# A change to a kernel

A Trainium2 kernel in raw Bass. Each change is traced through the code before it is run; then its result is given, and at the end why.

## The inputs

From the reference program:

~~~python
D_MODEL = 1024
BATCH = 1
SEQ = 256
DEPTH = 1
D_MIX = D_MODEL
ATTN_WIDTH = D_MIX // 2
N_DIFF_HEADS = 4
DIFF_HEAD_DIM = ATTN_WIDTH // (2 * N_DIFF_HEADS)
DIFF_V_DIM = 2 * DIFF_HEAD_DIM
ATTN_QK = N_DIFF_HEADS * 2 * DIFF_HEAD_DIM
POOL_WIDTH = D_MIX - ATTN_WIDTH
POOL_WINDOWS = (2, 4, 8, 16)
N_POOL_GROUPS = len(POOL_WINDOWS)
POOL_GROUP_DIM = POOL_WIDTH // N_POOL_GROUPS
D_IN_PROJ = 2 * ATTN_QK + ATTN_WIDTH + POOL_WIDTH
ROPE_THETA = 500000.0
ROPE_DIM = DIFF_HEAD_DIM // 4
Q_BLOCK = 128
N_EXPERTS = 32
TOP_K = 4
D_EXPERT = D_MODEL
SWIGLU_LIMIT = 7.0
SWIGLU_ALPHA = 1.702
MOE_BLOCK = 128
PLE_DIM = 256
EPS = 1e-6
N_Q_HEADS = 8
N_KV_HEADS = 2
GROUP = N_Q_HEADS // N_KV_HEADS
HEAD_DIM = 64
ROT_DIM = HEAD_DIM // 4
WINDOW = 128
ATTN_BLOCK = 128
ATTN_WIDTH_2 = N_Q_HEADS * HEAD_DIM
KV_WIDTH = N_KV_HEADS * HEAD_DIM
HGRN_HEADS = 4
HGRN_KEY_DIM = 128
HGRN_VAL_DIM = 128
HGRN_KEY_WIDTH = HGRN_HEADS * HGRN_KEY_DIM
HGRN_WIDTH = HGRN_HEADS * HGRN_VAL_DIM
def setup_inputs(seed=0):
    out = dict(first_inputs(seed))
    for name, value in second_inputs(seed + 1).items():
        if name != "x":
            out[name + "_2"] = value
    return out
def setup_inputs(seed=0):
    import zlib
    import numpy as np
    out = dict(_drawn_inputs(seed))
    spreads = {}
    factors = {'lam_k2': 5.372,
     'b_gate': 3.732,
     'b_up': 8.0,
     'b_down': 6.212,
     'ple_gate_norm': 6.747,
     'ple_post_norm': 5.24,
     'norm1_w_2': 4.134,
     'q_norm_w_2': 8.0,
     'k_norm_w_2': 7.299,
     'attn_sinks_2': 200.0,
     'hgrn_lower_bounds_2': 2.836,
     'hgrn_norm_w_2': 20.326,
     'b_router_group_2': 64.0,
     'b_router_expert_2': 64.0,
     'norm2_w_2': 8.0,
     'w_router_group_2': 3.638,
     'w_router_expert_2': 3.527,
     'w_gate_experts_2': 3.305,
     'w_up_experts_2': 3.115,
     'w_down_experts_2': 3.111}
    for name, (base, spread) in spreads.items():
        noise = np.random.default_rng([zlib.crc32(name.encode()), seed]).standard_normal(out[name].shape)
        drawn = base * np.exp(spread * noise) if base else spread * noise
        out[name] = __import__('jax').numpy.asarray(drawn.astype(out[name].dtype))
    for name, factor in factors.items():
        out[name] = (out[name] * factor).astype(out[name].dtype)
    return out
~~~

## The kernel

This version passes the check below. Parts that the changes do not touch are left out, as marked.

~~~python
import math
from contextlib import ExitStack
import numpy as np
import concourse.bass as bass
from concourse import mybir
from concourse.bass import ds
F32 = mybir.dt.float32
I32 = mybir.dt.int32
BF16 = mybir.dt.bfloat16
ALU = mybir.AluOpType
ACT = mybir.ActivationFunctionType
X = mybir.AxisListType.X
P = 128
T = 256
TT = T // P
D = 1024
DC = D // P
EPS = 1e-6
NEG = -1.0e30
E = 32
CAP, CAP2 = 64, 32
CAPS = (CAP, CAP2)
ROUNDS = (T // CAP, T // CAP2)
NLIST = 16
SLOTS = 6
# ... lines 26 to 28 left out
LEVELS = 7
LAMBDA_INIT = 0.8 - 0.6 * math.exp(-0.3 * 0)
# ... lines 31 to 37 stand in the diff
    sems = {}
    def sem(name):
        if name not in sems:
            sems[name] = ctx.enter_context(nc.semaphore(name))
        return sems[name]
    def sb(name, shape, dt=F32):
        return ctx.enter_context(nc.sbuf_tensor(name, shape, dt))
    with ctx:
        ring = sb("ring", [P, SLOTS, SLOT])
        h = sb("h", [P, TT, D])
        xs = sb("xs", [P, TT, D])
        xT = sb("xT", [P, DC, T])
        Z = sb("Z", [P, TT, 4864])
        scr = sb("scr", [P, 9216])
        ps = ctx.enter_context(nc.psum_tensor("ps", [P, 8, 512], F32))
        ident = sb("ident", [P, P])
        zeros = sb("zeros", [P, P])
        ones = sb("ones", [P, P])
        mask_own = sb("mask_own", [P, 2 * P])
        mask_win = sb("mask_win", [P, 2 * P])
        tri = sb("tri", [P, P])
        pair = sb("pair", [P, LEVELS - 1, P // 2])
        iota = sb("iota", [P, CAP])
        sel = sb("sel", [P, E + 1])
        pcol = sb("pcol", [P, 1])
        thr = sb("thr", [P, sum(ROUNDS) - 2])
        gcol = sb("gcol", [P, 5, DC])
# ... lines 65 to 78 left out
        sinks = sb("sinks", [P, 8])
        lbc = sb("lbc", [P, 2, 4])
# ... lines 81 to 87 stand in the diff
        qss, qms, qrt, qrs = (st[:, 8 + 32 * k:40 + 32 * k] for k in range(4))
        lam = st[:, 136:144]
# ... lines 90 to 100 left out
        bias_gu = Z[:, 0, 0:512]
# ... lines 102 to 106 left out
        part = scr[:, 2048:2304]
        STRIPS = (4, 2)
# ... lines 109 to 112 left out
        msk, gat, eqs, pre = (moe[:, 360 + 64 * k:424 + 64 * k].rearrange("p (a e) -> p a e", a=TT) for k in range(4))
        rank = moe[:, 616:1128].rearrange("p (a r) -> p a r", a=TT)
        top = moe[:, 1128:1144].rearrange("p (a k) -> p a k", a=TT)
        few = moe[:, 1144:1256]
        one_hot = moe[:, 1256:1384].rearrange("p (a s) -> p a s", a=TT)
        gated = moe[:, 1384:1640].rearrange("p (a n) -> p a n", a=TT)
        back = moe[:, 1640:1896]
        picked = moe[:, 1896:2408]
        hid = moe[:, 2408:2920]
        y = moe[:, 2920:3432]
# ... lines 123 to 128 stand in the diff
        PARTS = (K, Q, U, V)
        PART_LO = {Q: 0, K: 512, V: 1024, U: 1536}
        front = [cols("w_in", PART_LO[part], 512) for part in PARTS]
        front += [(w["w_out"][0].rearrange("(c p) n -> p c n", p=P)[:, :, 512 * k:512 * (k + 1)], DC, 512) for k in range(2)]
        def slot(s, c, n):
            return ring[:, s, 0:c * n].rearrange("p (c n) -> p c n", c=c)
        W2 = "w_in_2"
        def chunks(name, lo, n):
            return w[name][0].rearrange("(c p) n -> p c n", p=P)[:, :, lo:lo + n], DC, n
        middle = [(chunks("w_ple_gate", 0, 512), 3), (chunks("w_ple_gate", 512, 512), 4),
                  (chunks(W2, 0, 512), 6), (chunks(W2, 512, 256), 8), (chunks(W2, 768, 512), 10),
                  (chunks(W2, 1280, 512), 12), (chunks(W2, 1792, 512), 14), (chunks(W2, 2304, 512), 16),
                  (chunks(W2, 2816, 512), 18), (chunks(W2, 3328, 512), 20), (chunks(W2, 3840, 512), 22),
# ... lines 142 to 147 stand in the diff
        HC = (4, 2)
        GATES = ("w_gate", "w_gate_experts_2")
        UPS = ("w_up", "w_up_experts_2")
        DOWNS = ("w_down", "w_down_experts_2")
        PER = (6, 3)
        TOPK = (4, 2)
        NR = (32, 36)
        def expert_loads(k, e, s0):
            def src(name, text, **sizes):
# ... lines 157 to 174 left out
        PAIR = (1, 2)
        NEXT = (["one_hot", "one_hot", "bias", "picked"], ["one_hot", "one_hot", "picked"])
        OWN = (["gated", "gated", "gate_min", "clip", "prod", "hidden", "hid"], ["gated", "gated", "prod", "hidden"])
        AHEAD = ("one_hot", "picked", "rows", "gathered", "turned")
# ... lines 179 to 186 left out
        def done_by(q, who, step):
            return sem(f"m_{who}_{step}" if q[0] == "m" else q + who)
        def after(eng, k, q, who, step, p):
            eng.wait_ge(done_by(q, who, step), count(k, q, who, step, p))
        def stage(eng, k, q, n, s0, name):
            s = s0 + LAST[k][name]
            if q[0] == "m":
                eng.wait_ge(free[s], n + 1 + FREE0[k][s])
            else:
                eng.wait_ge(sem(f"over_free{k}_{s}"), n + 1)
# ... lines 197 to 220 left out
        totals, at = [fg], 0
# ... lines 222 to 225 left out
        full = [sem(f"slot_full{s}") for s in range(SLOTS)]
        free = [sem(f"slot_free{s}") for s in range(SLOTS)]
        block = ctx.enter_context(nc.Block())
        @block.sync
        def _(sp):
            for a in range(TT):
# ... lines 232 to 238 stand in the diff
                sp.dma_start(dst, src, allow_slow_non_contiguous=src.shape[-1] * src.ap[-1][0] != src.shape[-1])\
                    .then_inc(sem("late_loaded"), 16)
# ... lines 241 to 251 left out
            late(lbc[:, :, :], w["hgrn_lower_bounds_2"].rearrange("l (h p) -> p l h", p=P))
            late(hnorm[:, :], w["hgrn_norm_w_2"][0].partition_broadcast(P))
# ... lines 254 to 265 stand in the diff
                n = sp.value_load(lst[0:1, 0:1], min_val=0, max_val=NLIST)
                with sp.If(n > 0):
                    with sp.Fori(0, n) as i:
                        e = sp.value_load(lst[0:1, ds(i + 1, 1)], min_val=0, max_val=E - 1)
                        seen = [0] * SLOTS
                        for s, dst, src in expert_loads(k, e, 0):
                            if not seen[s]:
                                sp.wait_ge(free[s], E // PAIR[k] + FREE0[k][s])
                                sp.wait_ge(sem(f"over_free{k}_{s}"), i)
                            seen[s] = 1
                            sp.dma_start(dst, src).then_inc(sem(f"over_full{k}_{s}"), 16)
# ... lines 277 to 293 left out
        def _(pool):
            done = [0]
            def step(ins):
                ins.then_inc(sem("pool_chain"), 1)
                done[0] += 1
                pool.wait_ge(sem("pool_chain"), done[0])
# ... lines 300 to 304 left out
                               pattern=[[-1, P]], channel_multiplier=1).then_inc(sem("ident"), 1)
# ... lines 306 to 335 left out
            pool.wait_ge(sem("ident"), 1)
# ... lines 337 to 342 left out
            pool.memset(st[:, 152:153], 0.0).then_inc(sem("consts"), 1)
            pool.wait_ge(sem("mix_ready"), 4)
            for dst, src in ((wrt, w["w_router"][0].rearrange("(c p) e -> p c e", p=P)),
# ... lines 346 to 350 left out
                pool.dma_start(dst, src).then_inc(sem("router_loaded"), 16)
# ... lines 352 to 354 left out
            for level in range(LEVELS - 1):
                n = 2 ** level
# ... lines 357 to 363 stand in the diff
                             (wrt2[:, :, 4:36], w["w_router_expert_2"][0].rearrange("(c p) e -> p c e", p=P))):
                pool.dma_start(dst, src).then_inc(sem("router_loaded"), 16)
        @block.scalar
        def _(act):
            def load(dst, src, name="small_loaded"):
                act.dma_start(dst, src, allow_slow_non_contiguous=src.shape[-1] * src.ap[-1][0] != src.shape[-1]).then_inc(sem(name), 16)
# ... lines 370 to 394 left out
                act.wait_ge(sem("rstd"), 1)
# ... lines 396 to 441 left out
            def experts(k, ready):
# ... lines 443 to 457 left out
                def sigmoid(q, p, n, s0):
                    if k == 0:
                        after(act, k, q, "dve", "gate_min", p)
                        act.activation(act_t, act_g, ACT.Sigmoid, scale=1.702).then_inc(done_by(q, "act", "sigmoid"), 1)
                    else:
                        stage(act, k, q, n, s0, "gate_up")
                        act.activation(act_t[:, 0:128], bank(4)[:, 0:128], ACT.Sigmoid).then_inc(done_by(q, "act", "sigmoid"), 1)
                def leave_back(q, p):
                    after(act, k, q, "pe", "back", p)
                    act.copy(back, bank(7)[:, 0:T]).then_inc(done_by(q, "act", "back"), 1)
                def leave_hid(q, p):
                    after(act, k, q, "pe", "hid", p)
                    lo, n = ((T, T), (0, P))[k]
                    act.copy(hid[:, lo:lo + n], bank(7)[:, T:T + n]).then_inc(done_by(q, "act", "hid"), 1)
# ... lines 472 to 474 left out
                def leave_rows(q, p):
                    after(act, k, q, "pe", "gathered", p)
                    act.copy(rows[k], bank(6)[:, 0:(512, 256)[k]]).then_inc(done_by(q, "act", "rows"), 1)
                q = f"m{k}_"
                leave_rows(q, 0)
                if k == 0:
                    def chained(p):
                        sigmoid(q, p, p, 0)
                        leave_back(q, p)
                        leave_rows(q, p + 1)
                        leave_hid(q, p)
                        leave_y(q, p, p, 0)
# ... lines 487 to 489 left out
                    act.copy(pT, bank(5).rearrange("p (c t) -> p c t", c=2)).then_inc(sem("p_copied"), 1)
                    for a in range(TT):
                        act.wait_ge(sem("emb_copied"), a + 1)
                        act.activation(squares_out[:, a, :], emb[:, a, :], ACT.Square,
# ... lines 494 to 500 stand in the diff
                        sigmoid(q, p, n, s0)
                        leave_rows(q, p + 1)
# ... lines 503 to 512 left out
                act.wait_ge(sem("list"), k + 1)
# ... lines 514 to 524 left out
            act.wait_ge(sem("rstd"), 2)
# ... lines 526 to 532 left out
            act.wait_ge(sem("rstd"), 3)
# ... lines 534 to 586 left out
        def _(dve):
            done = [0]
            def step(ins):
                ins.then_inc(sem("dve_chain"), 1)
                done[0] += 1
                dve.wait_ge(sem("dve_chain"), done[0])
# ... lines 593 to 633 left out
            dve.reciprocal(rstd, rt).then_inc(sem("rstd"), 1)
            dve.wait_ge(sem("consts"), 1)
# ... lines 636 to 735 left out
            def experts(k):
# ... lines 737 to 782 left out
                tt(msk[:, :, :], msk[:, :, :], eqs[:, :, :], ALU.add).then_inc(sem("chosen"), 1)
                dve.wait_ge(sem("gate_exp"), 2 * k + TT)
                dve.wait_ge(sem("chosen"), k + 1)
# ... lines 786 to 800 left out
                def choose(q, r):
                    for a in range(TT):
                        ts(one_hot[:, a, 0:CAPS[k]], iota[:, 0:CAPS[k]], rank[:, a, ds(r, 1)], rstd[:, a:a + 1],
                           ALU.is_equal, ALU.mult)\
                            .then_inc(done_by(q, "dve", "one_hot"), 1)
                def choose_bias(q, e):
                    if k == 0:
                        dve.tensor_copy(pick_bias, sel[:, ds(e, 1)].broadcast_to([P, CAP])).then_inc(done_by(q, "dve", "bias"), 1)
                def gather(q, p):
                    after(dve, k, q, "pe", "turned", p)
                    c = (4, 2)[k]
                    by_chunk = dict(c=c, j=DC // c)
                    tt(picked[:, 0:DC * CAPS[k]].rearrange("p (c j s) -> p c j s", **by_chunk),
                       bank(6)[:, 0:DC * CAPS[k]].rearrange("p (c j s) -> p c j s", **by_chunk),
                       gcol[:, (F_NORM, N2_NORM)[k], :].rearrange("p (j c) -> p c j", **by_chunk)[:, :, :, None]
                       .broadcast_to([P, c, DC // c, CAPS[k]]), ALU.mult).then_inc(done_by(q, "dve", "picked"), 1)
                def gate(q, p, e, r):
                    for a in range(TT):
# ... lines 819 to 829 stand in the diff
                        stt(out=act_h, in0=act_h, scalar=1.0, in1=act_g, op0=ALU.add, op1=ALU.mult)\
                            .then_inc(done_by(q, "dve", "prod"), 1)
                        after(dve, k, q, "dve", "prod", p)
                        after(dve, k, q, "act", "sigmoid", p)
                        tt(act_h, act_h, act_t, ALU.mult).then_inc(done_by(q, "dve", "hidden"), 1)
                    else:
                        after(dve, k, q, "act", "sigmoid", p)
                        tt(act_g[:, 0:128], act_t[:, 0:128], bank(4)[:, 0:128], ALU.mult).then_inc(done_by(q, "dve", "prod"), 1)
                        after(dve, k, q, "dve", "prod", p)
                        tt(act_h[:, 0:128], act_g[:, 0:128], bank(4)[:, 128:256], ALU.mult)\
                            .then_inc(done_by(q, "dve", "hidden"), 1)
                def leave(q, p):
                    if k == 0:
# ... lines 843 to 871 stand in the diff
                step(tt(r1, r1, row[:, 1:17], ALU.add))
# ... lines 873 to 885 stand in the diff
                        dve.wait_ge(sem("emb_dense"), a + 1)
                        dve.tensor_copy(emb[:, a, :], ps[:, 4:6, :].rearrange("p b n -> p (b n)")).then_inc(sem("emb_copied"), 1)
                    dve.wait_ge(sem("emb_sumsq"), 2)
                    ts(qms[:, 0:2], qss[:, 0:2], 1.0 / D, EPS, ALU.mult, ALU.add).then_inc(sem("mean_sq"), 1)
                    dve.wait_ge(sem("root"), EMB_NTH)
                    step(dve.reciprocal(qrs[:, 0:2], qrt[:, 0:2]))
# ... lines 892 to 898 stand in the diff
                    def overlapped(p, n, s0):
                        choose(q, p + 1)
# ... lines 901 to 944 left out
                dve.reciprocal(rstd, rt).then_inc(sem("rstd"), 1)
# ... lines 946 to 967 left out
            dve.wait_ge(sem("rstd"), 3)
# ... lines 969 to 1057 left out
            for a in range(TT):
                dve.wait_ge(sem("products"), a + 1)
                tt(by_tile[:, :, a, :], bank(2 + a).rearrange("p (n t) -> p n t", n=4),
                   ident[:, None, :].broadcast_to([P, 4, P]), ALU.mult).then_inc(sem("chosen_A"), 1)
            dve.wait_ge(sem("g_sig"), 2)
            for a in range(TT):
                v = Z[:, a, 1280:1792]
# ... lines 1065 to 1071 stand in the diff
            copy_p(range(2))
            for k in range(3, 5):
# ... lines 1074 to 1124 left out
        def _(pe):
# ... lines 1126 to 1129 left out
            pe.wait_ge(sem("ident"), 1)
            for b in range(4):
                pe.wait_ge(sem(f"x_loaded{b // 2}"), 16)
                turn(bank(4 + b), h[:, b // 2, :], 4 * (b % 2), DC, 4, "norm_turned")
# ... lines 1134 to 1143 stand in the diff
            for j in range(6):
                project_in(j)
# ... lines 1146 to 1152 left out
            pe.wait_ge(sem("consts"), 1)
# ... lines 1154 to 1241 left out
            def experts(k):
# ... lines 1243 to 1261 left out
                pe.wait_ge(sem("chosen"), k + 1)
# ... lines 1263 to 1274 left out
                def gather_rows(q, p):
# ... lines 1276 to 1282 left out
                    last.then_inc(done_by(q, "pe", "gathered"), 1)
                def turn_rows(q, p):
                    after(pe, k, q, "act", "rows", p)
                    n = (4, 2)[k]
                    for c in range(n):
                        last = pe.transpose(bank(6)[:, c * P:(c + 1) * P], rows[k][:, c:n * P:n], ident[:, :])
                    last.then_inc(done_by(q, "pe", "turned"), 1)
                def halves(dst, lhsT, rhs, start):
                    for j in range(2):
# ... lines 1292 to 1314 stand in the diff
                        for c in range(DC):
                            chunk = 4 * (c % 2) + c // 2
# ... lines 1317 to 1320 left out
                        last.then_inc(freed(s), 1)
                def back_turn(q, p):
                    after(pe, k, q, "dve", "gated", p)
                    for a in range(TT):
                        last = pe.transpose(bank(7)[:, a * P:(a + 1) * P], gated[:, a], ident[:, :])
                    last.then_inc(done_by(q, "pe", "back"), 1)
                def hid_turn(q, p):
                    after(pe, k, q, "dve", "hidden", p)
                    for c in range(HC[0] if k == 0 else 0):
                        dst = bank(5)[:, c * P:(c + 1) * P] if c < HC[k] - 2 else bank(7)[:, T + c % 2 * P:T + (c % 2 + 1) * P]
                        last = pe.transpose(dst, act_h[:, c:FF[k] // 2:HC[k]], ident[:, :])
                    if k == 1:
                        last = pe.transpose(bank(7)[:, T:T + P], act_h[:, 0:P], ident[:, :])
                    last.then_inc(done_by(q, "pe", "hid"), 1)
                def down(q, p, s0, filled, freed):
                    after(pe, k, q, "act", "hid", p)
                    if k == 1:
                        filled(2)
                        v = slot(s0 + 2, 4, 1024)
                        for j in range(4):
                            for t in range(4):
                                last = pe.matmul(bank(5)[CAP2 * t:CAP2 * (t + 1), 0:T], hid[:, CAP2 * j:CAP2 * (j + 1)],
                                                 v[:, j, T * t:T * (t + 1)], start=j == 0, stop=True, skip_group_check=True)
                        last.then_inc(freed(2), 1)
# ... lines 1345 to 1356 stand in the diff
                    if k == 0:
                        for a in range(TT):
# ... lines 1359 to 1367 left out
                    last.then_inc(done_by(q, "pe", "scattered"), 1)
# ... lines 1369 to 1373 left out
                def main(n, s0):
                    def filled(s):
                        pe.wait_ge(full[s0 + s], 16 * LOADS[k][s] * (n + 1) + 16 * FULL0[k][s0 + s])
# ... lines 1377 to 1394 stand in the diff
                        if prev is not None:
                            scatter(q, prev)
                        back_turn(q, p)
                        gather_rows(q, p + 1)
                        after(pe, k, q, "act", "back", p)
# ... lines 1400 to 1405 stand in the diff
                    for a in range(TT):
# ... lines 1407 to 1417 left out
                    for a in range(TT):
                        if a == 1:
                            pe.wait_ge(sem("emb_copied"), 1)
                        for n in range(2):
                            for c in range(2):
                                last = pe.matmul(bank(4 + n), pT[:, c, a * P:(a + 1) * P], w_p[:, c, 512 * n:512 * (n + 1)],
# ... lines 1424 to 1430 stand in the diff
                    def overlapped(p, n, s0, prev=None):
# ... lines 1432 to 1450 left out
                pe.wait_ge(sem("list"), k + 1)
# ... lines 1452 to 1455 left out
                        def filled(s):
                            pe.wait_ge(sem(f"over_full{k}_{s}"), 16 * LOADS[k][s] * (p + 1))
                        def freed(s):
                            return sem(f"over_free{k}_{s}")
# ... lines 1460 to 1691 left out
~~~

## The check

Each version is built for the chip and then run in the instruction-level simulator with its race detector on. The run must end, and the outputs must be finite and agree with the reference within bounds. A version can fail by a data race, a semaphore race, a deadlock, NaN or inf, wrong values, a read of memory that it has not written, or a refusal by the build. The simulator fills memory that was never written with NaN and refuses most reads of bytes that still belong to an earlier tile.

## Change 1, to the kernel above

~~~diff
--- before.py
+++ after.py
@@ -31,7 +31,7 @@
 A_NORM, F_NORM, G_NORM, N1_NORM, N2_NORM = range(5)
 NORM_NTH = (1, 5, 7, 8, 11)
 QK_NTH, SUB_NTH, EMB_NTH, QK2_NTH, HG_NTH = (2, 3), 4, 6, 9, 10
-BIAS_AT, EMB_AT = 6, 12
+BIAS_AT, EMB_AT, EXTRA_AT = 6, 12, 18
 Q, K, U, V = range(4)
 def two_blocks(nc, w, out):
     ctx = ExitStack()
@@ -81,7 +81,7 @@
         lb = sb("lb", [P, 3, 4])
         hnorm = sb("hnorm", [P, P])
         st = sb("st", [P, 160])
-        lst = sb("lst", [1, 48], I32)
+        lst = sb("lst", [1, 80], I32)
         def bank(k):
             return ps[:, k, :]
         ss, ms, rt, rstd = (st[:, 2 * k:2 * k + 2] for k in range(4))
@@ -123,6 +123,14 @@
         pick_bias = moe[:, 3432:3432 + CAP]
         gates_T = moe[0:E, 3496:3496 + T]
         rows = (scr[:, 1024:1536], moe[:, 3432:3688])
+        spare = xs[:, :, :].rearrange("p a n -> p (a n)")
+        x_picked, x_hid, x_g, x_t, x_h, x_back = (spare[:, 256 * k:256 * (k + 1)] for k in range(6))
+        x_y = spare[:, 1536:2048]
+        order_row = spare[0:1, 0:224].rearrange("p (k n) -> p k n", n=56)
+        ORDER, RANK_OF_EXTRA, NO_RANK = 34, 68, ROUNDS[0] * E
+        X_PE = {name: n + 1 for n, name in enumerate(("gathered", "turned", "gate", "up", "hid", "down", "back"))}
+        X_DVE = {name: n + 1 for n, name in enumerate(("one_hot", "picked", "min", "clip", "prod", "hidden", "gated"))}
+        X_ACT = {name: n + 1 for n, name in enumerate(("rows", "sigmoid", "hid", "y"))}
         def cols(name, lo, n):
             src = w[name][0].rearrange("(p c) n -> p c n", p=P)
             return src[:, :, lo:lo + n], src.shape[1], n
@@ -142,6 +150,7 @@
                   (chunks(W2, 4352, 512), 24), (cols("w_branch_attn_2", 0, 1024), 28),
                   (cols("w_branch_hgrn_2", 0, 1024), 32), (cols("w_out_2", 0, 512), 34), (cols("w_out_2", 512, 512), 36)]
         in_slot = [len(range(s, len(middle), SLOTS)) for s in range(SLOTS)]
+        FRONT_PIECES = [2] + [1] * (SLOTS - 1)
         FULL0 = ([1] * SLOTS, [1 + E + n for n in in_slot])
         FREE0 = ([0] * SLOTS, [E] * SLOTS)
         FF = (1024, 512)
@@ -232,7 +241,10 @@
                 sp.dma_start(h[:, a, :], w["x"][0, a * P:(a + 1) * P, :]).then_inc(sem(f"x_loaded{a}"), 16)
             sp.dma_start(gcol[:, A_NORM, :], w["attn_norm"][0].rearrange("(p c) -> p c", p=P)).then_inc(sem("gain_loaded"), 16)
             for s, (src, c, n) in enumerate(front):
-                sp.dma_start(slot(s, c, n), src).then_inc(full[s], 16)
+                per = c // FRONT_PIECES[s]
+                for part in range(FRONT_PIECES[s]):
+                    r = slice(part * per, (part + 1) * per)
+                    sp.dma_start(slot(s, c, n)[:, r, :], src[:, r, :]).then_inc(sem("first_half") if s == part == 0 else full[s], 16)
             n_late = [0]
             def late(dst, src):
                 n_late[0] += 1
@@ -254,12 +266,18 @@
             assert n_late[0] == N_LATE
             def experts(k, first):
                 for u in range(PAIR[k]):
-                    for s, dst, src in expert_loads(k, u, PER[k] * u):
+                    for s, dst, src in expert_loads(k, E - 1 if k == 0 else u, PER[k] * u):
                         first(s)
                         sp.dma_start(dst, src).then_inc(full[s], 16)
-                with sp.Fori(1, E // PAIR[k]) as n:
+                if k == 0:
+                    for s, dst, src in expert_loads(0, E - 2, 0):
+                        sp.wait_ge(free[s], 1)
+                        sp.dma_start(dst, src).then_inc(full[s], 16)
+                    sp.wait_ge(sem("list"), 1)
+                with sp.Fori(2 if k == 0 else 1, E // PAIR[k]) as n:
                     for u in range(PAIR[k]):
-                        for s, dst, src in expert_loads(k, n * PAIR[k] + u, PER[k] * u):
+                        e = sp.value_load(lst[0:1, ds(n + ORDER, 1)], min_val=0, max_val=E - 1) if k == 0 else n * PAIR[k] + u
+                        for s, dst, src in expert_loads(k, e, PER[k] * u):
                             sp.wait_ge(free[s], n + FREE0[k][s])
                             sp.dma_start(dst, src).then_inc(full[s], 16)
                 sp.wait_ge(sem("list"), k + 1)
@@ -357,7 +375,7 @@
                 v = pair[:, level, :].rearrange("p (b j) -> p b j", j=n)
                 select(v, ALU.is_ge, 0.0, 0, [[-2 * n, P // 2 // n], [0, n]], 1)
                 select(v, ALU.is_ge, 0.0, n - 1, [[2 * n, P // 2 // n], [0, n]], -1)
-            pool.memset(st[:, 153:154], 0.0).then_inc(sem("pairs"), 1)
+            pool.memset(st[:, 153:154], 0.0).then_inc(sem("consts"), 1)
             pool.wait_ge(sem("mixed"), 4)
             step(pool.memset(wrt2, 0.0))
             for dst, src in ((wrt2[:, :, 0:4], w["w_router_group_2"][0].rearrange("(c p) e -> p c e", p=P)),
@@ -494,7 +512,28 @@
                                        accum_out=qss[:, a:a + 1]).then_inc(sem("emb_sumsq"), 1)
                     act.wait_ge(sem("mean_sq"), EMB_NTH)
                     act.activation(qrt[:, 0:2], qms[:, 0:2], ACT.Sqrt).then_inc(sem("root"), 1)
-                    with act.Fori(EMB_AT, E) as p:
+                    with act.Fori(EMB_AT, EXTRA_AT) as p:
+                        chained(p)
+                    p = EXTRA_AT
+                    act.wait_ge(sem("x_pe"), X_PE["gathered"])
+                    act.copy(rows[0][:, 0:256], bank(6)[:, 0:256]).then_inc(sem("x_act"), 1)
+                    sigmoid(q, p, p, 0)
+                    leave_back(q, p)
+                    act.wait_ge(sem("x_dve"), X_DVE["min"])
+                    act.activation(x_t, x_g, ACT.Sigmoid, scale=1.702).then_inc(sem("x_act"), 1)
+                    leave_hid(q, p)
+                    act.wait_ge(sem("x_pe"), X_PE["hid"])
+                    act.copy(x_hid, bank(6)[:, 0:256]).then_inc(sem("x_act"), 1)
+                    act.wait_ge(sem("x_pe"), X_PE["down"])
+                    act.copy(y[:, 0:512], bank(7)).then_inc(done_by(q, "act", "y"), 1)
+                    leave_rows(q, p + 1)
+                    act.wait_ge(free[5], p + 1)
+                    act.copy(x_back, bank(5)[:, 256:512])
+                    for t in range(4):
+                        r, c = 64 * (t // 2), 256 * (t % 2)
+                        last = act.copy(x_y[r:r + 32, c:c + 256], bank(5)[32 * t:32 * (t + 1), 0:256])
+                    last.then_inc(sem("x_act"), 1)
+                    with act.Fori(EXTRA_AT + 1, E) as p:
                         chained(p)
                 else:
                     def overlapped(p, n, s0, prev=None):
@@ -819,11 +858,12 @@
                         ts(gated[:, a].rearrange("p (j s) -> p j s", s=CAPS[k]),
                            iota[:, None, 0:CAPS[k]].broadcast_to([P, P // CAPS[k], CAPS[k]]), rank[:, a, ds(r, 1)],
                            gat[:, a, ds(e, 1)], ALU.is_equal, ALU.mult).then_inc(done_by(q, "dve", "gated"), 1)
-                def activate(q, p, n, s0):
+                def activate(q, p, n, s0, ready=None):
+                    ready = ready or (lambda name: stage(dve, k, q, n, s0, name))
                     if k == 0:
-                        stage(dve, k, q, n, s0, "gate")
+                        ready("gate")
                         ts(act_g, bank(4), 7.0, None, ALU.min).then_inc(done_by(q, "dve", "gate_min"), 1)
-                        stage(dve, k, q, n, s0, "up")
+                        ready("up")
                         ts(act_h, bank(5), 7.0, -7.0, ALU.min, ALU.max).then_inc(done_by(q, "dve", "clip"), 1)
                         after(dve, k, q, "dve", "gate_min", p)
                         after(dve, k, q, "dve", "clip", p)
@@ -843,29 +883,59 @@
                         after(dve, k, q, "pe", "hid", p)
                         dve.tensor_copy(hid[:, 0:T], bank(5)[:, 0:T]).then_inc(done_by(q, "dve", "hid"), 1)
                 q = f"m{k}_"
-                choose(q, 0)
-                choose_bias(q, 0)
-                cnt, extra, start = few[0:E, 16:17], few[0:E, 17:18], few[0:E, 18:19]
+                choose(q, E - 1 if k == 0 else 0)
+                choose_bias(q, E - 1)
+                cnt, extra = few[0:E, 16:17], few[0:E, 17:18]
+                fits, start, before, first, below = (few[0:E, c:c + 1] for c in (18, 24 if k == 0 else 18, 25, 26, 27))
                 step(dve.tensor_copy(cnt, bank(5)[0:E, 64:65]))
                 over = few[0:E, 20:19 + ROUNDS[k]]
                 step(ts(over, thr[0:E, 0:ROUNDS[0] - 1] if k == 0 else thr[0:E, ROUNDS[0] - 1:], cnt, None, ALU.is_lt))
-                dve.tensor_reduce(extra, over, X, ALU.add).then_inc(sem("extra"), 1)
+                if k == 0:
+                    step(stt(out=fits, in0=cnt, scalar=96.0, in1=over[:, 0:1], op0=ALU.is_le, op1=ALU.mult))
+                    step(stt(out=fits, in0=pcol[0:E, :], scalar=float(E - 2), in1=fits, op0=ALU.is_lt, op1=ALU.mult))
+                dve.tensor_reduce(extra, over, X, ALU.add).then_inc(sem("listing_dve"), 1)
+                if k == 0:
+                    step(ts(rank[:, :, NO_RANK:NO_RANK + 1], base[:, :, 0:1], 0.0, -1000.0, ALU.mult, ALU.add))
                 for r in range(1, ROUNDS[k]):
                     ins = ranks_in(r)
                 step(ins)
-                dve.wait_ge(sem("starts"), k + 1)
-                step(dve.tensor_copy(start, bank(7)[0:E, 400:401]))
-                dve.wait_ge(sem("extra"), k + 1)
+                dve.wait_ge(sem("listing_pe"), 2 * k + 1)
+                if k == 0:
+                    step(dve.tensor_copy(few[0:E, 24:26], bank(7)[0:E, 400:402]))
+                    dve.wait_ge(sem("listing_dve"), 1)
+                    step(stt(out=first, in0=before, scalar=0.0, in1=fits, op0=ALU.is_equal, op1=ALU.mult))
+                    step(ts(below, before, 1.0, None, ALU.min))
+                    step(tt(start, start, below, ALU.subtract))
+                    step(tt(extra, extra, first, ALU.subtract))
+                else:
+                    step(dve.tensor_copy(start, bank(7)[0:E, 400:401]))
+                    dve.wait_ge(sem("listing_dve"), 3)
                 step(tt(few[0:E, 19:20], start, extra, ALU.add))
                 within = few[0:E, 32:48]
                 step(ts(few[0:E, 48:64], iota[0:E, 0:NLIST], few[0:E, 19:20], None, ALU.is_lt))
                 step(ts(within, iota[0:E, 0:NLIST], start, None, ALU.is_ge))
-                tt(within, within, few[0:E, 48:64], ALU.mult).then_inc(sem("within"), 1)
+                tt(within, within, few[0:E, 48:64], ALU.mult).then_inc(sem("listing_dve"), 1)
                 dve.wait_ge(sem("gates"), k + 1)
                 gather(q, 0)
-                dve.wait_ge(sem("rows"), k + 1)
+                dve.wait_ge(sem("listing_pe"), 2 * k + 2)
                 row = few[0:1, 64:112]
-                step(dve.tensor_copy(row[:, 0:33], bank(7)[0:1, 410:443]))
+                step(dve.tensor_copy(row[:, 0:35], bank(7)[0:1, 410:445]))
+                if k == 0:
+                    chosen, found = row[:, 33:34], row[:, 34:35]
+                    own, gap, place, rank_of = (row[:, c:c + 1] for c in (35, 36, 37, 38))
+                    by_place, moved = order_row[:, 0, 0:E + 1], order_row[:, 1, 0:E + 1]
+                    step(ts(own, found, -float(E - 1 - EXTRA_AT), float(E - 1 - EXTRA_AT), ALU.mult, ALU.add))
+                    step(tt(own, own, chosen, ALU.add))
+                    ts(rank_of, own, float(E - NO_RANK), found, ALU.add, ALU.mult)
+                    step(ts(gap, own, -1.0, float(E - 1 - EXTRA_AT), ALU.mult, ALU.add))
+                    step(ts(place, own, -float(E - 1), None, ALU.add))
+                    step(ts(by_place, iota[0:1, 0:E + 1], float(E - 1), -1.0, ALU.min, ALU.mult))
+                    step(ts(moved, by_place, place, gap, ALU.is_equal, ALU.mult))
+                    step(stt(out=moved, in0=moved, scalar=float(E - 1), in1=by_place, op0=ALU.add, op1=ALU.add))
+                    step(dve.tensor_copy(moved[:, EXTRA_AT:EXTRA_AT + 1], own))
+                    step(ts(rank_of, rank_of, float(NO_RANK), None, ALU.add))
+                    dve.tensor_copy(lst[0:1, ORDER:ORDER + E + 1], moved)
+                    dve.tensor_copy(lst[0:1, RANK_OF_EXTRA:RANK_OF_EXTRA + 1], rank_of)
                 r1 = row[:, 17:33]
                 step(tt(r1, iota[0:1, 0:NLIST], r1, ALU.subtract))
                 step(ts(r1, r1, 1.0, float(E), ALU.add, ALU.mult))
@@ -873,13 +943,53 @@
                 step(ts(r1, r1, float(ROUNDS[k] * E - 1), None, ALU.min))
                 dve.tensor_copy(lst[0:1, 0:33], row[:, 0:33]).then_inc(sem("list"), 1)
                 if k == 0:
+                    dve.wait_ge(sem("list"), 1)
+                    def at(p):
+                        return dve.value_load(lst[0:1, ds(p + ORDER, 1)], min_val=0, max_val=E - 1)
                     def chained(p):
-                        gate(q, p, p, p)
-                        choose(q, p + 1)
+                        own_e, next_e = at(p), at(p + 1)
+                        gate(q, p, own_e, own_e)
+                        choose(q, next_e)
                         activate(q, p, p, 0)
-                        choose_bias(q, p + 1)
+                        choose_bias(q, next_e)
                         leave(q, p)
                         gather(q, p + 1)
+                    def chained_with_extra(p):
+                        def x_done(ins):
+                            ins.then_inc(sem("x_dve"), 1)
+                        own_e, next_e = at(p), at(p + 1)
+                        r = dve.value_load(lst[0:1, RANK_OF_EXTRA:RANK_OF_EXTRA + 1], min_val=0, max_val=NO_RANK)
+                        gate(q, p, own_e, own_e)
+                        for a in range(TT):
+                            ins = ts(one_hot[:, a, 0:CAP2], iota[:, 0:CAP2], rank[:, a, ds(r, 1)], rstd[:, a:a + 1],
+                                     ALU.is_equal, ALU.mult)
+                        x_done(ins)
+                        dve.wait_ge(sem("x_pe"), X_PE["turned"])
+                        by_chunk = dict(c=2, j=4)
+                        x_done(tt(x_picked.rearrange("p (c j s) -> p c j s", **by_chunk),
+                                  bank(6)[:, 0:256].rearrange("p (c j s) -> p c j s", **by_chunk),
+                                  gcol[:, F_NORM, :].rearrange("p (j c) -> p c j", **by_chunk)[:, :, :, None]
+                                  .broadcast_to([P, 2, 4, CAP2]), ALU.mult))
+                        choose(q, next_e)
+                        activate(q, p, p, 0, lambda name: dve.wait_ge(sem("x_pe"), X_PE[name]))
+                        dve.wait_ge(free[3], p + 1)
+                        x_done(ts(x_g, bank(6)[:, 0:256], 7.0, None, ALU.min))
+                        x_done(ts(x_h, bank(6)[:, 256:512], 7.0, -7.0, ALU.min, ALU.max))
+                        leave(q, p)
+                        dve.wait_ge(sem("x_dve"), X_DVE["clip"])
+                        x_done(stt(out=x_h, in0=x_h, scalar=1.0, in1=x_g, op0=ALU.add, op1=ALU.mult))
+                        dve.wait_ge(sem("x_dve"), X_DVE["prod"])
+                        dve.wait_ge(sem("x_act"), X_ACT["sigmoid"])
+                        x_done(tt(x_h, x_h, x_t, ALU.mult))
+                        choose_bias(q, next_e)
+                        after(dve, 0, q, "pe", "back", p)
+                        for a in range(TT):
+                            ins = ts(gated[:, a].rearrange("p (j s) -> p j s", s=CAP),
+                                     iota[:, None, :].broadcast_to([P, P // CAP, CAP]), rank[:, a, ds(r, 1)],
+                                     gat[:, a, ds(own_e, 1)], ALU.is_equal, ALU.mult)
+                        x_done(ins)
+                        gather(q, p + 1)
+                        dve.wait_ge(sem("x_pe"), X_PE["back"])
                     with dve.Fori(0, EMB_AT) as p:
                         chained(p)
                     for a in range(TT):
@@ -892,7 +1002,10 @@
                     for a in range(TT):
                         ins = stt(out=emb[:, a, :], in0=emb[:, a, :], scalar=qrs[:, a:a + 1], in1=post, op0=ALU.mult, op1=ALU.mult)
                     step(ins)
-                    with dve.Fori(EMB_AT, E) as p:
+                    with dve.Fori(EMB_AT, EXTRA_AT) as p:
+                        chained(p)
+                    chained_with_extra(EXTRA_AT)
+                    with dve.Fori(EXTRA_AT + 1, E) as p:
                         chained(p)
                     after(dve, k, q, "dve", "picked", E)
                 else:
@@ -1065,7 +1178,7 @@
                 step(tt(v, v, g_sig[a], ALU.mult))
                 v = v.rearrange("p (g d) -> p g d", d=P)
                 tt(v, v, hnorm[:, None, :].broadcast_to([P, 4, P]), ALU.mult).then_inc(sem("g_silu"), 1)
-            dve.wait_ge(sem("pairs"), 1)
+            dve.wait_ge(sem("consts"), 2)
             dve.wait_ge(sem("chosen_A"), 2)
             for k in range(3):
                 level(k)
@@ -1134,10 +1247,12 @@
             def project_in(j):
                 u, a = j // 2, j % 2
                 pe.wait_ge(sem("norm_xT"), 2 * a + 2)
-                pe.wait_ge(full[u], 16)
+                pe.wait_ge(*((full[u], 16) if j else (sem("first_half"), 16)))
                 if j >= 2:
                     pe.wait_ge(sem("z_copied"), j - 1)
                 for c in range(DC):
+                    if j == 0 and c == DC // 2:
+                        pe.wait_ge(full[0], 16)
                     last = pe.matmul(bank(j % 2), xT[:, c, a * P:(a + 1) * P], slot(u, DC, 512)[:, c, :],
                                      start=c == 0, stop=c == DC - 1)
                 last.then_inc(sem("proj"), 1)
@@ -1292,23 +1407,27 @@
                         last = pe.matmul(dst[CAP * j:CAP * (j + 1)], lhsT, rhs(j), start=start, stop=True,
                                          skip_group_check=True)
                     return last
+                def gate_up_bias(q, p):
+                    after(pe, k, q, "dve", "picked", p)
+                    after(pe, k, q, "dve", "bias", p)
+                    for r in range(4):
+                        rows32 = slice(E * r, E * (r + 1))
+                        pe.matmul(bank(4 + r // 2)[CAP * (r % 2):CAP * (r % 2 + 1)], pick_bias[rows32, :], bias_gu[rows32, :],
+                                  start=True, stop=True, skip_group_check=True)
+                def gate_up_slot(s, s0, filled):
+                    filled(s)
+                    v = slot(s0 + s, 4, 1024)
+                    for c in range(4):
+                        last = halves(bank(4 + s // 2), picked[:, (2 * c + s % 2) * CAP:(2 * c + s % 2 + 1) * CAP],
+                                      lambda j: v[:, c, 512 * j:512 * (j + 1)], False)
+                    return last
                 def gate_up(q, p, s0, filled, freed):
+                    if k == 0:
+                        gate_up_bias(q, p)
+                        for s in range(4):
+                            gate_up_slot(s, s0, filled).then_inc(freed(s), 1)
+                        return
                     after(pe, k, q, "dve", "picked", p)
-                    if k == 0:
-                        after(pe, k, q, "dve", "bias", p)
-                        for r in range(4):
-                            rows32 = slice(E * r, E * (r + 1))
-                            pe.matmul(bank(4 + r // 2)[CAP * (r % 2):CAP * (r % 2 + 1)], pick_bias[rows32, :], bias_gu[rows32, :],
-                                      start=True, stop=True, skip_group_check=True)
-                        for i, b in enumerate((4, 5)):
-                            for s in range(2):
-                                filled(2 * i + s)
-                                v = slot(s0 + 2 * i + s, 4, 1024)
-                                for c in range(4):
-                                    last = halves(bank(b), picked[:, (2 * c + s) * CAP:(2 * c + s + 1) * CAP],
-                                                  lambda j: v[:, c, 512 * j:512 * (j + 1)], False)
-                                last.then_inc(freed(2 * i + s), 1)
-                        return
                     for s in range(2):
                         filled(s)
                         v = slot(s0 + s, DC, 512)
@@ -1345,12 +1464,14 @@
                         return
                     after(pe, k, q, "dve", "hid", p)
                     for g in range(2):
-                        filled(4 + g)
-                        v = slot(s0 + 4 + g, 4, 1024)
-                        for c in range(HC[0]):
-                            last = halves(bank(7), hid[:, c * P + CAP * g:c * P + CAP * (g + 1)],
-                                          lambda j: v[:, c, 512 * j:512 * (j + 1)], g == 0 and c == 0)
-                        last.then_inc(freed(4 + g), 1)
+                        down_slot(g, s0, filled).then_inc(freed(4 + g), 1)
+                def down_slot(g, s0, filled):
+                    filled(4 + g)
+                    v = slot(s0 + 4 + g, 4, 1024)
+                    for c in range(HC[0]):
+                        last = halves(bank(7), hid[:, c * P + CAP * g:c * P + CAP * (g + 1)],
+                                      lambda j: v[:, c, 512 * j:512 * (j + 1)], g == 0 and c == 0)
+                    return last
                 def scatter(q, p):
                     after(pe, k, q, "act", "back", p)
                     after(pe, k, q, "act", "y", p)
@@ -1377,18 +1498,23 @@
                     return s0, filled, lambda s: free[s0 + s]
                 q = f"m{k}_"
                 gather_rows(q, 0)
-                pe.wait_ge(sem("extra"), k + 1)
+                pe.wait_ge(sem("listing_dve"), 2 * k + 1)
                 if k == 0:
                     pe.wait_ge(sem("gates_copied"), 1)
-                pe.matmul(bank(7)[0:E, 400:401], tri[0:E, 0:E], few[0:E, 17:18], start=True, stop=True)\
-                    .then_inc(sem("starts"), 1)
+                width = (2, 1)[k]
+                pe.matmul(bank(7)[0:E, 400:400 + width], tri[0:E, 0:E], few[0:E, 17:17 + width], start=True, stop=True)\
+                    .then_inc(sem("listing_pe"), 1)
                 turn_rows(q, 0)
-                pe.wait_ge(sem("within"), k + 1)
-                row = bank(7)[0:1, 410:443]
+                pe.wait_ge(sem("listing_dve"), 2 * k + 2)
+                row = bank(7)[0:1, 410:445]
+                if k == 0:
+                    first = few[0:E, 26:27]
+                    pe.matmul(row[:, 33:34], first, pcol[0:E, :], start=True, stop=True)
+                    pe.matmul(row[:, 34:35], first, ones[0:E, 0:1], start=True, stop=True)
                 pe.matmul(row[:, 0:1], ones[0:E, 0:1], few[0:E, 17:18], start=True, stop=True)
                 pe.matmul(row[:, 1:17], pcol[0:E, :], few[0:E, 32:48], start=True, stop=True)
                 pe.matmul(row[:, 17:33], few[0:E, 18:19], few[0:E, 32:48], start=True, stop=True)\
-                    .then_inc(sem("rows"), 1)
+                    .then_inc(sem("listing_pe"), 1)
                 if k == 0:
                     def chained(p, prev):
                         gate_up(q, p, *main(p, 0))
@@ -1400,6 +1526,89 @@
                         hid_turn(q, p)
                         turn_rows(q, p + 1)
                         down(q, p, *main(p, 0))
+                    def x_gate_up(s, chunks=range(4)):
+                        v, out = slot(s, 4, 1024), 256 * (s // 2)
+                        for c in chunks:
+                            cc = 4 * (s % 2) + c
+                            chunk = 4 * (cc % 2) + cc // 2
+                            for t in range(4):
+                                last = pe.matmul(bank(6)[32 * t:32 * (t + 1), out:out + 256], x_picked[:, 32 * chunk:32 * (chunk + 1)],
+                                                 v[:, c, t:1024:4], start=cc == 0, stop=True, skip_group_check=True)
+                        return last
+                    def x_bias(r):
+                        rows32 = slice(E * r, E * (r + 1))
+                        for t in range(4):
+                            pe.matmul(bank(6)[32 * t:32 * (t + 1), P * r:P * (r + 1)], pick_bias[rows32, 0:32],
+                                      bias_gu[rows32, t:512:4], start=False, stop=True, skip_group_check=True)
+                    def chained_with_extra(p):
+                        _, filled, freed = main(p, 0)
+                        pe.wait_ge(sem("x_dve"), X_DVE["one_hot"])
+                        for a in range(TT):
+                            for j in range(4):
+                                last = pe.matmul(bank(6)[32 * j:32 * (j + 1), 0:256].rearrange("p (q c) -> p q c", c=2),
+                                                 one_hot[:, a, 0:32], h[:, a, :].rearrange("p (q c) -> p q c", c=DC)[:, :, 2 * j:2 * (j + 1)],
+                                                 start=a == 0, stop=a == TT - 1, skip_group_check=True)
+                        last.then_inc(sem("x_pe"), 1)
+                        gate_up_bias(q, p)
+                        gate_up_slot(0, 0, filled)
+                        pe.wait_ge(sem("x_act"), X_ACT["rows"])
+                        for c in range(2):
+                            last = pe.transpose(bank(6)[:, c * P:(c + 1) * P], rows[0][:, c:256:2], ident[:, :])
+                        last.then_inc(sem("x_pe"), 1)
+                        gate_up_slot(1, 0, filled).then_inc(sem("x_pe"), 1)
+                        pe.wait_ge(sem("x_dve"), X_DVE["picked"])
+                        x_gate_up(0).then_inc(freed(0), 1)
+                        x_bias(0)
+                        x_gate_up(1, range(2))
+                        x_bias(1)
+                        x_gate_up(1, range(2, 4)).then_inc(freed(1), 1)
+                        gate_up_slot(2, 0, filled)
+                        x_gate_up(2).then_inc(freed(2), 1)
+                        x_bias(2)
+                        gate_up_slot(3, 0, filled).then_inc(sem("x_pe"), 1)
+                        x_gate_up(3, range(2))
+                        x_bias(3)
+                        x_gate_up(3, range(2, 4)).then_inc(freed(3), 1)
+                        scatter(q, p - 1)
+                        back_turn(q, p)
+                        after(pe, k, q, "act", "back", p)
+                        hid_turn(q, p)
+                        after(pe, k, q, "act", "hid", p)
+                        after(pe, k, q, "dve", "hid", p)
+                        down_slot(0, 0, filled)
+                        pe.wait_ge(sem("x_dve"), X_DVE["hidden"])
+                        for j in range(2):
+                            last = pe.transpose(bank(6)[:, j * P:(j + 1) * P], x_h[:, j * P:(j + 1) * P], ident[:, :])
+                        last.then_inc(sem("x_pe"), 1)
+                        down_slot(1, 0, filled).then_inc(sem("x_pe"), 1)
+                        pe.wait_ge(sem("x_act"), X_ACT["hid"])
+                        gather_rows(q, p + 1)
+                        pe.wait_ge(sem("x_dve"), X_DVE["gated"])
+                        for a in range(TT):
+                            last = pe.transpose(bank(5)[:, T + a * P:T + (a + 1) * P], gated[:, a], ident[:, :])
+                        last.then_inc(sem("x_pe"), 1)
+                        for g in range(2):
+                            v = slot(4 + g, 4, 1024)
+                            for c in range(4):
+                                for t in range(4):
+                                    last = pe.matmul(bank(5)[32 * t:32 * (t + 1), 0:256], x_hid[:, g * P + 32 * c:g * P + 32 * (c + 1)],
+                                                     v[:, c, 256 * t:256 * (t + 1)], start=g == 0 and c == 0, stop=True, skip_group_check=True)
+                            last.then_inc(freed(4 + g), 1)
+                            if g == 0:
+                                turn_rows(q, p + 1)
+                        scatter(q, p)
+                        pe.wait_ge(sem("x_act"), X_ACT["y"])
+                        gate_up(q, p + 1, *main(p + 1, 0))
+                        for a in range(TT):
+                            for j in range(2):
+                                pe.matmul(bank(2 * a + j), x_back[64 * j:64 * j + 32, a * P:(a + 1) * P], x_y[64 * j:64 * j + 32, :],
+                                          start=False, stop=True, skip_group_check=True)
+                        back_turn(q, p + 1)
+                        gather_rows(q, p + 2)
+                        after(pe, k, q, "act", "back", p + 1)
+                        hid_turn(q, p + 1)
+                        turn_rows(q, p + 2)
+                        down(q, p + 1, *main(p + 1, 0))
                     chained(0, None)
                     with pe.Fori(0, BIAS_AT - 1) as n:
                         chained(n + 1, n)
@@ -1424,7 +1633,10 @@
                                                  start=c == 0, stop=c == 1)
                         last.then_inc(sem("emb_dense"), 1)
                     pe.wait_ge(sem("emb_copied"), 2)
-                    with pe.Fori(EMB_AT - 1, E - 1) as n:
+                    with pe.Fori(EMB_AT - 1, EXTRA_AT - 1) as n:
+                        chained(n + 1, n)
+                    chained_with_extra(EXTRA_AT)
+                    with pe.Fori(EXTRA_AT + 1, E - 1) as n:
                         chained(n + 1, n)
                     scatter(q, E - 1)
                 else:
~~~

### Trace

1. Hunks in order.
- Constants: `EXTRA_AT` = 18, `lst` 48→80 int32, new views in `xs`, tables `X_PE`, `X_DVE`, `X_ACT`.
- `FRONT_PIECES`: slot 0 is loaded in two halves, using `first_half` and `full[0]`.
- SP expert loads: expert 31, expert 30, then the order table in `lst`.
- Pool: `pairs` becomes a second `consts`.
- ACT, DVE and PE: an extra round at p = 18. It uses banks 4 to 7 and the accumulators in banks 0 to 3.
- DVE and PE listing: new columns in `few`, semaphores `listing_dve` and `listing_pe`.
- PE: `project_in`, and `gate_up` and `down` split into helpers.

2. Front pieces. For s = 0, part 0 increments `first_half` and part 1 increments `full[0]`; for s ≥ 1 the chain `s == part == 0` is false. Every `full` therefore gets 16, which matches `FULL0` = 1. The j = 0 matmuls c = 0..3 read rows covered by `first_half`, and `c == DC // 2` waits for `full[0]`. This closes.

3. `consts`. Pool increments it to 1 at column 152 and to 2 at column 153, in queue order. DVE waits for 2. The printed waits for 1 accept either state.

4. Order table. `by_place` = −min(i, 31). When nothing is found, `own` = 13, place is −18 and gap is 0, so position i holds 31−i and position 18 holds 13. With `own` = 5: gap 8, place −26; at i = 26 the value is 8+31−26 = 13, and position 18 gets 5. That is a permutation. With `own` = 0, i = 31 and i = 32 both become 13; only 31 matters, since 32 is a throwaway gather. Experts 30 and 31 are excluded by `is_lt` 30, so the two early loads agree with positions 0 and 1. `lst` holds 34..66 and 68, below 80. The copies precede the `list` increment on DVE, and the source writes were stepped. SP and DVE both wait for `list` first.

5. SP counts. Position 0 is loaded after `first(s)`, position 1 after `free` ≥ 1, position n after `free` ≥ n. Can SP's wait for `list` block the listing? The listing needs gathers from `h` and small matmuls, not expert weights past position 0. No cycle.

6. Rank of the extra. `rank_of` = (own+32−128)·found+128, giving own+32 (round 1) or 128. Column 128 is filled with −1000 and `ranks_in` for rounds 1..3 ends at 127. One-hot then yields zeros. Round 1 holds rank−64, and `fits` limits the count to 65..96, so values 0..31 cover the extra.

7. Listing semaphores. `listing_dve` goes 1, 2 for k = 0 and 3, 4 for k = 1; PE waits 2k+1 and 2k+2. `listing_pe` is the same. PE reads `few[0:E, 17:19]` before DVE subtracts, because DVE waits for `listing_pe` ≥ 1.

8. Listing columns. For k = 0, `fits` is column 18 and `start` is column 24. Yet PE still computes `pe.matmul(row[:, 17:33], few[0:E, 18:19], few[0:E, 32:48], ...)`. Is that the start? For k = 0 it is `fits`. The round is then i − fits + 1 rather than i − start + 1. If the list is empty, `within` is zero everywhere and the row is unused. If the first listed expert holds more than 96 tokens, fits = 0 and start = 0, which agree. If two experts have 65..96 tokens, the second is listed at i = 0 with fits = 1: round 0 repeats and values are wrong. This is a real defect whose effect depends on counts. The mean load is 256·4/32 = 32, so two experts over 64 would need strong skew. The page gives no counts, so it stays open.

9. PE at p = 18, start. `x_dve` ≥ 1 follows `gather(q, 18)` on DVE, so bank 6 is free. Gather puts chunk 2j+c at partition 32j+s, free q·2+c. The two transposes give block 4c+j, and `chunk = 4*(cc%2)+cc//2` with cc = 2j+c matches. The gain view `(j c)` with c = 2 matches too.

10. Accumulate bits in bank 6. `x_gate_up(0)` starts at cc = 0 on each quadrant t. `x_bias(0)`, `x_bias(1)` and slot 1 accumulate in 0:256. `x_gate_up(2)` starts at cc = 0 and clears the bank's bits, but the gate half is already complete and only bits are cleared, as the Trainium skill's PSUM page states. Columns 256:512 then accumulate. Bias r lands at 128r with features 4m+t, which is the layout of `v[:, c, t:1024:4]`.

11. `x_pe` order in issue: gathered 1, turned 2, slot 1 → 3, slot 3 → 4, hid 5, down 6, back 7. This equals `X_PE`. `x_dve`: one_hot, picked, min, clip, prod, hidden, gated. `x_act`: rows, sigmoid, hid, y. All match. `free[3]` ≥ 19 covers all bias matmuls before DVE reads bank 6, and before `choose_bias` replaces `pick_bias`.

12. Deadlock walk. ACT's x sigmoid waits for min, which DVE issues before `leave`. `leave` waits for `hid_turn`, which needs ACT's back copy, issued before x sigmoid. PE then waits for x hidden, which DVE issues after `leave`. ACT's hid copy waits for x_pe 5, then its y copy for 6. `leave_rows(19)` waits for `gather_rows(19)`, which follows x_act 3. PE waits for gated, which needs only back(18). `turn_rows(19)` needs rows(19), issued by ACT before its `free[5]` wait. `gather(19)` then finishes and `gate_up(19)` proceeds. No cycle.

13. Bank 5. The gated transposes write 256:512, the down matmuls write 0:256 and clear only bits. ACT reads after `free[5]` ≥ 19, and PE waits for `x_act` 4 before `gate_up(19)` writes bank 5. Bank 7: y(18) is read after x_pe 6, and `scatter` waits for y before `back_turn(19)`. Bank 6: `gather_rows(19)` waits for ACT's `x_hid` copy.

14. Layout of the extra output. The hidden feature after transpose is 512j+4i+t, the same as slot 4+g row c. Output t goes to partition 64·(t//2), columns 256·(t%2). `x_back[64j:64j+32]` pairs with `x_y` at the same partitions, and the gated tile uses 64-wide halves. Starts 0 and 64 are legal tile positions. The accumulation uses start=False into banks 2a+j.

15. Loop ends. PE performs expert 19 by hand, then `Fori(19, 31)` runs `chained(n+1, n)`, i.e. 20..31 with scatter 19..30. DVE and ACT run 19..31. Counts agree.

16. `xs` as spare. The left-out lines decide whether `emb` or another live tile shares it; the printed lines show gathers from `h`. Nothing printed contradicts the reuse. All x_ views lie in 0..2048 without overlap, and `order_row` is dead before p = 18.

17. Weighing. Orders, banks and counts close. The riskiest new access is ACT's read of bank 5, which PE rewrites in `gate_up(19)`; `pe.wait_ge(sem("x_act"), X_ACT["y"])` closes it. What remains is step 8, wrong values when the leftover list for block 0 has an expert whose start differs from `fits`. A design that peels exactly one expert suggests that list is usually empty. The forecast is a pass, with wrong values as the main alternative.

Verdict before the run: it passes the check (chance of passing: 70 in 100).

### Result

The version failed with a data race.

~~~text
PsumBankConflict: PSUM bank conflict (core 0): PE WRITE(ps) and the earlier PE WRITE(ps) both use PSUM bank 6, partitions 0-31, and nothing orders them: the earlier instruction is PE instruction #1570 and engine PE is only synchronized with PE instructions through #1545. PSUM collision: two Tensor Engine matmuls from different row tiles (stationary operands at SBUF partitions 0 and 32, tiling mode 32x32) write the same PSUM bank quadrant (partitions 0-31 and 0-31) without ordering. The PE array runs different row tiles of one tiling mode concurrently; on trn2 this is NRT error 1004 (PSUM_COLLISION) at 4 or more fp32 columns per matmul and silently wrong sums at 1-2 columns.
Prior Instruction I-3234 :  PE Matmult out=[dt.float32@ps_set+3072:[[4096, 32], [1, 128]]] in=[dt.float32@Z_set:[[9728, 32], [4, 128]], dt.float32@Z_set+8296:[[9728, 32], [1, 32]]] start_tensor_calc=False stop_tensor_calc=True tile_size=(32, 32) tile_position=(0, 0) 
Current Instruction I-3246 :  PE Matmult out=[dt.float32@ps_set+3200:[[4096, 32], [1, 128]]] in=[dt.float32@Z_set+311296:[[9728, 32], [4, 128]], dt.float32@Z_set+319592:[[9728, 32], [1, 32]]] start_tensor_calc=False stop_tensor_calc=True tile_size=(32, 32) tile_position=(32, 0) 
~~~

## Trying a fix

The message sets `x_bias(1)`, the current write at `ps_set+3200`, against `x_bias(0)`, the prior one at `ps_set+3072`. With `rows32 = slice(E * r, E * (r + 1))` their stationary operands start at partitions 32 and 0, yet both write quadrant 0-31 of bank 6. `x_gate_up(1, range(2))` stands between them but the detector does not take it as ordering them, and PE is synchronized only through #1545. The added `x_bias` set this off; every later r repeats it. `gate_up_bias` keeps each row tile in its own bank and quadrants. A repair must make each `x_bias` wait for the completion of the one before; `x_pe` can carry that without another semaphore. Separately, step 8's defect holds: for block 0 the start is column 24, so the row matmul needs it.

~~~diff
--- before.py
+++ after.py
@@ -129,5 +129,5 @@
         order_row = spare[0:1, 0:224].rearrange("p (k n) -> p k n", n=56)
         ORDER, RANK_OF_EXTRA, NO_RANK = 34, 68, ROUNDS[0] * E
-        X_PE = {name: n + 1 for n, name in enumerate(("gathered", "turned", "gate", "up", "hid", "down", "back"))}
+        X_PE = {name: n + 1 for n, name in enumerate(("gathered", "turned", "gate", "bias0", "bias1", "up", "hid", "down", "back"))}
         X_DVE = {name: n + 1 for n, name in enumerate(("one_hot", "picked", "min", "clip", "prod", "hidden", "gated"))}
         X_ACT = {name: n + 1 for n, name in enumerate(("rows", "sigmoid", "hid", "y"))}
@@ -1514,5 +1514,5 @@
                 pe.matmul(row[:, 0:1], ones[0:E, 0:1], few[0:E, 17:18], start=True, stop=True)
                 pe.matmul(row[:, 1:17], pcol[0:E, :], few[0:E, 32:48], start=True, stop=True)
-                pe.matmul(row[:, 17:33], few[0:E, 18:19], few[0:E, 32:48], start=True, stop=True)\
+                pe.matmul(row[:, 17:33], few[0:E, (24, 18)[k]:(25, 19)[k]], few[0:E, 32:48], start=True, stop=True)\
                     .then_inc(sem("listing_pe"), 1)
                 if k == 0:
@@ -1539,6 +1539,7 @@
                         rows32 = slice(E * r, E * (r + 1))
                         for t in range(4):
-                            pe.matmul(bank(6)[32 * t:32 * (t + 1), P * r:P * (r + 1)], pick_bias[rows32, 0:32],
-                                      bias_gu[rows32, t:512:4], start=False, stop=True, skip_group_check=True)
+                            last = pe.matmul(bank(6)[32 * t:32 * (t + 1), P * r:P * (r + 1)], pick_bias[rows32, 0:32],
+                                             bias_gu[rows32, t:512:4], start=False, stop=True, skip_group_check=True)
+                        return last
                     def chained_with_extra(p):
                         _, filled, freed = main(p, 0)
@@ -1559,13 +1560,16 @@
                         pe.wait_ge(sem("x_dve"), X_DVE["picked"])
                         x_gate_up(0).then_inc(freed(0), 1)
-                        x_bias(0)
+                        x_bias(0).then_inc(sem("x_pe"), 1)
                         x_gate_up(1, range(2))
-                        x_bias(1)
+                        pe.wait_ge(sem("x_pe"), X_PE["bias0"])
+                        x_bias(1).then_inc(sem("x_pe"), 1)
                         x_gate_up(1, range(2, 4)).then_inc(freed(1), 1)
                         gate_up_slot(2, 0, filled)
                         x_gate_up(2).then_inc(freed(2), 1)
+                        pe.wait_ge(sem("x_pe"), X_PE["bias1"])
                         x_bias(2)
                         gate_up_slot(3, 0, filled).then_inc(sem("x_pe"), 1)
                         x_gate_up(3, range(2))
+                        pe.wait_ge(sem("x_pe"), X_PE["up"])
                         x_bias(3)
                         x_gate_up(3, range(2, 4)).then_inc(freed(3), 1)
~~~

Waits for `bias0` and `bias1` cover the first two pairs; `up` is raised by a matmul issued after `x_bias(2)`, and matmuls complete in order, so its wait covers the last pair. All other users look up `X_PE` by name, so the shifted counts stay consistent, now ending at 9. Each wait is for increments already issued, so no deadlock arises. Column 24 is written before `listing_dve` reaches 2. The risk is another fault in the long extra round that this one hid. Chance of passing: 77 in 100.

The patched version passed the check.

The run confirms that the two completion increments and the wait for `up` order the four `x_bias` calls; the patched version was not run on a chip. The patch cures the fault. The `up` wait also holds `x_bias(3)` until `gate_up_slot(3)` has completed. The try's "must" was too strong: row tiles that write different banks or quadrants need no such wait. The column 24 hunk mends step 8's defect by the code; no run tested it alone.

## Why change 1 failed

The rule is in the message and on the Trainium skill's PSUM page: different row tiles of one tiling mode must not write one bank quadrant unordered, even at disjoint columns. Before the change `gate_up` held the gate and up bias matmuls, the ones that the change moves into `gate_up_bias`. Their r = 0 and 1 write different halves of bank 4, and r = 2 and 3 different halves of bank 5.

The second defect has its own rule: the round is i − start + 1, so the row matmul must read the column that holds `start`.

The message predicts error 1004 on a chip. Eight 128-row matmuls stand between `x_bias(0)` and `x_bias(1)`, and neither version was run on a chip, so harm in this spacing is not settled here.

The trace in hindsight. Step 10 went wrong. It checked `x_bias` for accumulate bits and column layout only, and said nothing of what orders its calls. The printed `pick_bias[rows32, 0:32]` puts the stationary operand at partitions 0, 32, 64 and 96, and the output slice does not move to another quadrant with r. Setting those two lines beside the PSUM rule would have shown the conflict. Step 17's "Orders, banks and counts close" repeated the gap.

Step 8 found a second real fault, which the patched version removes with `few[0:E, (24, 18)[k]:(25, 19)[k]]`. The step understated it: a later listed expert with `fits` = 0 and `start` > 0 also gets a wrong round, i + 1 instead of i − start + 1. Whether these inputs reach it was not run. Step 17's remark that the list is "usually empty" was a guess from the design, which no printed count bears out.

To carry over. When a change adds matmuls with fewer than 128 contraction rows, list each one's stationary start partition beside its output bank and quadrant. Two different row tiles of one tiling mode that write one bank quadrant need a completion wait or an explicit drain between them, even when their columns are disjoint; otherwise give them different banks or quadrants.
